# A change to a kernel

A Trainium2 kernel in raw Bass. Each change is traced through the code before it is run; then its result is given, and at the end why.

## The inputs

From the reference program:

~~~python
D_MODEL = 2048
BATCH = 1
SEQ = 256
DEPTH = 1
GRID_W = 64
MIX_WIDTH = D_MODEL
CONV_WIDTH = MIX_WIDTH // 2
NA_HEADS = 16
NA_HEAD_DIM = (MIX_WIDTH - CONV_WIDTH) // NA_HEADS
NA_WIDTH = NA_HEADS * NA_HEAD_DIM
CONV_KERNEL = 31
WIN_ROWS_MAX = 8
WIN_COLS = 16
D_FF = 4 * D_MODEL
IN_COLS = 2 * CONV_WIDTH + 3 * NA_WIDTH
RMS_EPS = 1e-6
LN_EPS = 1e-5
NEG_INF = -1e30
H_A = 8
DQK_A = 128
DV_A = 256
D_A = H_A * DV_A
QK_A = H_A * DQK_A
CHUNK = 64
CONV_K = 4
H_B = 16
D_NOPE = 128
D_ROPE = 64
D_HQK = D_NOPE + D_ROPE
D_VB = 128
D_B = H_B * D_VB
Q_LORA = 512
KV_LORA = 512
Q_BLOCK = 128
ROPE_THETA = 10000.0
EPS = 1e-6
NEG_INF_2 = -1e30
SPLIT_SIZES = (QK_A, QK_A, D_A, D_A, H_A, H_A, D_A, Q_LORA, KV_LORA, D_ROPE, D_B, D_MODEL, D_MODEL)
N_IN = sum(SPLIT_SIZES)
_drawn_inputs = setup_inputs
def setup_inputs(seed=0):
    out = dict(first_inputs(seed))
    for name, value in second_inputs(seed + 1).items():
        if name != "x":
            out[name + "_2"] = value
    return out
def setup_inputs(seed=0):
    import zlib
    import numpy as np
    out = dict(_drawn_inputs(seed))
    spreads = {}
    factors = {'b_dw': 4.26,
     'conv_ln_b': 7.153,
     'rpb': 8.0,
     'norm_g_2': 8.0,
     'mlstm_norm_g_2': 8.0,
     'q_lat_g_2': 8.0,
     'kv_lat_g_2': 8.0,
     'q_norm_g_2': 8.0,
     'k_norm_g_2': 8.0}
    for name, (base, spread) in spreads.items():
        noise = np.random.default_rng([zlib.crc32(name.encode()), seed]).standard_normal(out[name].shape)
        drawn = base * np.exp(spread * noise) if base else spread * noise
        out[name] = __import__('jax').numpy.asarray(drawn.astype(out[name].dtype))
    for name, factor in factors.items():
        out[name] = (out[name] * factor).astype(out[name].dtype)
    return out
~~~

## The kernel

This version passes the check below. Parts that the changes do not touch are left out, as marked.

~~~python
from contextlib import ExitStack
from dataclasses import dataclass
import numpy as np
import concourse.bass as bass
from concourse import mybir
F32 = mybir.dt.float32
F32R = mybir.dt.float32r
I32 = mybir.dt.int32
ALU = mybir.AluOpType
ACT = mybir.ActivationFunctionType
AX = mybir.AxisListType
P = 128
NB = 512
# ... lines 14 to 26 left out
C_ID, C_MASK, C_MASKT, C_INVF = 0, 128, 512, 640
# ... lines 28 to 44 left out
    def add(*a, **k):
        out.append(Stripe(*a, **k))
# ... lines 47 to 112 left out
        s.first, s.last, s.pair = u, u + s.kts // s.per - 1, i % 2
# ... lines 114 to 117 left out
        self.part, self.slot = part, -2
# ... lines 119 to 121 left out
class Later:
    def __init__(self, earlier, base):
        later = isinstance(earlier, Later)
        self.sem, self.base = (earlier.sem, earlier.base + base) if later else (earlier, base)
class Waits:
    def __init__(self, engine):
        self.engine, self.past = engine, {}
    def wait_ge(self, sem, value):
        if isinstance(sem, Later):
            sem, value = sem.sem, sem.base + value
        if value > self.past.get(sem.name, 0):
            self.engine.wait_ge(sem, value)
            self.past[sem.name] = value
# ... lines 135 to 141 left out
def two_blocks(nc, d, out):
    with ExitStack() as ctx:
        def sb(name, shape, dt=F32):
            return ctx.enter_context(nc.sbuf_tensor(name, shape, dt))
        def sem(name):
            return ctx.enter_context(nc.semaphore(name))
# ... lines 148 to 150 left out
        ta_hi, ta_lo = sb("ta_hi", [P, 16, 256], F32R), sb("ta_lo", [P, 16, 256], F32R)
# ... lines 152 to 156 left out
        CST = sb("cst", [P, NCST])
# ... lines 158 to 161 left out
        sps = [ctx.enter_context(nc.psum_tensor(f"s{i}", [P, NB], F32)) for i in range(4)]
        def ar(a, n):
            return AR[:, a - 4096:a - 4096 + n]
        def vec(name, i=0, n=1, parts=P):
            a = VEC[name][0] + i
            return VC[0:parts, a:a + n]
# ... lines 168 to 175 left out
        ident = CST[:, C_ID:C_ID + P]
# ... lines 177 to 183 left out
        def E(name):
            return 2 * by[name].last + 1
# ... lines 186 to 201 left out
        XR = ar(4096, 4096).rearrange("p (t n) -> p t n", t=2)
# ... lines 203 to 230 left out
        RS = {}
# ... lines 232 to 239 left out
        na_mx, na_sm, na_rc = ([stat(2) for _ in range(4)] for _ in range(3))
        gqk = stat(1)
        uN, eN, kss = stat(16), stat(16), stat(2)
        ml_dn, ml_ss, ml_t1, ml_sc = ([stat(2) for _ in range(2)] for _ in range(4))
        lat_ss = [stat(2) for _ in range(2)]
        ssq, ssr, ssk = ([stat(16).rearrange("p (t h) -> p t h", t=2) for _ in range(2)] for _ in range(3))
        at_mx, at_nb, at_sm, at_rc = ([stat(2) for _ in range(3)] for _ in range(4))
# ... lines 247 to 253 left out
        d_gs = [sem(f"d_gs{i}") for i in range(4)]
        d_ly, d_lg = [sem(f"d_ly{i}") for i in range(2)], [sem(f"d_lg{i}") for i in range(2)]
        d_lx = [sem(f"d_lx{i}") for i in range(4)]
        d_out = sem("d_out")
# ... lines 258 to 264 stand in the diff
            "up_t", "sm_t", "row_t", "row_n", "ml_s", "ml_o", "ml_t")
        act_own, x_h, x_sq, gate_t, a_c, u_c, cv0, qk_e, qk_c = sems(
            "act_own", "x_h", "x_sq", "gate_t", "a_c", "u_c", "cv0", "qk_e", "qk_c")
        v_e, na_e, na_tc, na_x, ya_h, ln_c, ln_z, ln_th, yc_h = sems(
# ... lines 269 to 275 left out
        rs_in, r_half, dve_own, x_l, u_d, cv, upad, na_m, na_r = sems(
            "rs_in", "r_half", "dve_own", "x_l", "u_d", "cv", "upad", "na_m", "na_r")
        ya_l, ln_b, ln_n, ln_y, yc_l, mx_b, mx_a, x_a, up_s, up_l = sems(
            "ya_l", "ln_b", "ln_n", "ln_y", "yc_l", "mx_b", "mx_a", "x_a", "up_s", "up_l")
# ... lines 280 to 287 left out
        at_s = Later(na_s, 16)
        at_t = Later(na_t, 16)
        at_o = Later(na_o, 16)
        qk2_t = Later(qk_t, 8)
        uq_t = Later(qk2_t, 8)
        lat_t = Later(u_t, 4)
        qr_t = Later(ya_t, 4)
# ... lines 295 to 313 stand in the diff
        va_e = Later(ln_z, 4)
        oa_t = Later(ln_th, 4)
        ga_t = Later(gate_t, 2)
        za_e = Later(a_c, 2)
        zb_e = Later(za_e, 4)
        gb_t = Later(ga_t, 4)
        yb_m = Later(mx_a, 6)
        yb_s = Later(ln_y, 4)
        dn_q = Later(mx_q, 8)
        out_a = Later(ln_b, 4)
        ORDER = ["r0", "ln", "mix0", "mix1", "x1", "dn0", "dn1", "x2", *(f"ml{h}" for h in range(8)), "lat0", "lat1", "q0", "k00", "k01",
                 "q1", "k10", "k11"]
        RSI = {n: i + 1 for i, n in enumerate(ORDER)}
        def ready(q, st, kt, t):
            n, p = st.name, kt // 2
            if st.T == "A":
                a = 0 if st.weight == "w_in" else X1 if st.weight == "w_up" else X2
# ... lines 331 to 340 stand in the diff
            elif n[0:3] == "mix":
                q.wait_ge(ya_h, p - 3)
                q.wait_ge(ya_l, p - 3)
            elif n[0:4] == "down":
                q.wait_ge(up_h, 4 * int(n[4]) + p % 4 + 1)
                q.wait_ge(up_l, 4 * int(n[4]) + p % 4 + 1)
            elif n[0:2] == "ya":
                q.wait_ge(ml_h, p + 1)
                q.wait_ge(ml_l, p + 1)
            elif n[0:2] == "yb":
# ... lines 351 to 381 left out
        B1, B2 = by["up00"].first, by["qk20"].first
# ... lines 383 to 388 left out
        def slots_and_splits():
            at = {}
            for v in range(NU):
                at.setdefault(2 * v - 9 if v < RING else done_slot(v - RING), []).append(v)
            return [(slot, at.get(slot, [])) for slot in range(-9, total_slots)]
        LN = E("v1") + 2
        NA0 = [E("v0") - 4 + 6 * i for i in range(8)] + [E("v1") + (-4, 0, 12, 16, 20, 24, 28, 32)[i] for i in range(8)]
        YA0 = [NA0[7] + 8, NA0[15] + 8]
        LNS = [LN, LN, LN + 1, LN + 1, LN + 4, LN + 4, LN + 6, LN + 6]
# ... lines 398 to 406 left out
        use = [(E(f"a{k // 2}") + 6 + k % 2, "u", k) for k in range(4)]
        use += [(E(("q0", "k0", "q1", "k1")[k // 2]) + 2 + k % 2, "qk", k) for k in range(8)]
        use += [(LNS[k], "ln", k) for k in range(8)]
# ... lines 410 to 413 left out
        use += [(E(f"uqn{k // 4}{k // 2 % 2}") + 2 + 2 * (k % 2), "uq", k) for k in range(8)]
        use += [(E(f"ukn{k // 4}{k // 2 % 2}") + 8 + 2 * (k % 2), "uk", k) for k in range(8)]
        use += [(E(f"ukn{k // 2}1") + 13 + k % 2, "kr", k) for k in range(4)]
        use += [(AO0[k // 2] + 2 * (k % 2), "ao", k) for k in range(8)]
# ... lines 418 to 424 stand in the diff
            empty = {b: [] for b in range(4)}
            def bank(b, *until):
                for s, v in empty[b]:
                    q.wait_ge(s, v)
                empty[b] = list(until)
                return sps[b]
            def turn(b, src, pair):
                for k in range(2):
                    for t in range(2):
                        c = (2 * pair + k) * P
                        ins = e.transpose(b[:, k * 256 + t * P:k * 256 + (t + 1) * P], src[:, t, c:c + P], ident)
                return ins
            def dense(u, j, tiles=(0, 1)):
                st = unit_of[u]
                kt = st.t0 + (u - st.first) * st.per + j
                c = st.cols
                first, last = u == st.first and j == 0, u == st.last and j == st.per - 1
# ... lines 442 to 446 left out
                for t in tiles:
                    ready(q, st, kt, t)
                hi, lo = (ta_hi, ta_lo) if st.T == "A" else (tb_hi, tb_lo)
# ... lines 450 to 509 left out
            def ya_side():
                for n in range(2):
                    for pair in range(2):
                        yield YA0[n] + 2 * pair
                        b = bank(TBK["ya", 2 * n + pair], (ya_h, 2 * n + pair + 1), (ya_l, 2 * n + pair + 1))
                        q.wait_ge(na_x, 8 * (n + 1))
                        turn(b, SG[2 + n], pair).then_inc(ya_t, 1)
            def ln_side():
                for g in range(4):
                    yield LNS[g]
                    t, hf = g // 2, g % 2
                    b = bank(TBK["ln", g], (ln_b, g + 1))
                    q.wait_ge(cv, 240)
                    for k in range(4):
                        ins = e.transpose(b[:, k * P:(k + 1) * P], CV[:, 4 * hf + k, t * P:(t + 1) * P], ident)
                    ins.then_inc(ln_t, 1)
                for pair in range(4):
                    yield LNS[4 + pair]
                    b = bank(TBK["ln", 4 + pair], (ln_z, pair + 1))
                    q.wait_ge(ln_n, 1)
                    turn(b, LNN, pair).then_inc(ln2_t, 1)
# ... lines 531 to 542 stand in the diff
                        yield E(f"up{i // 2}{i % 2}") + 3 + pair
                        k = 2 * i + pair
                        b = bank(k % 4, (up_h, k + 1), (up_l, k + 1))
                        q.wait_ge(up_s, i + 1)
                        turn(b, SG[i % 4], pair).then_inc(up_t, 1)
            def qk2_side():
                for n in range(4):
                    for pair in range(2):
                        yield E(f"qk2{n}") + 2 + 4 * pair
                        b = bank(TBK["qk2", 2 * n + pair], (qk2_p, 2 * n + pair + 1))
                        q.wait_ge(qk2_e, n + 1)
                        turn(b, SG[(0, 2, 3, 0)[n]], pair).then_inc(qk2_t.sem, 1)
            def row_side():
                yield E("small") + 6
                b = bank(0, (sm_c, 1))
                q.wait_ge(sm_e, 1)
                for t in range(2):
                    ins = e.transpose(b[:, 80 * t:80 * t + 80], STG[1][0:80, t * P:(t + 1) * P], ident[0:80, 0:80])
                ins.then_inc(sm_t, 1)
                yield E("small") + 10
                b = bank(1, (row_i, 1))
                q.wait_ge(sm_c, 1)
                for g in range(2):
                    for t in range(2):
                        ins = e.matmul(b[0:8, g * 256 + t * P:g * 256 + (t + 1) * P], SM[:, t, 8 * g:8 * g + 8], ident,
# ... lines 568 to 678 left out
            def y_side():
                for n in range(4):
                    for pair in range(2):
# ... lines 682 to 685 left out
                        turn(b, SG[2 + n % 2], pair).then_inc(yt_t.sem, 1)
# ... lines 687 to 710 left out
        def act(e):
# ... lines 712 to 714 left out
            def square_sum(src, into, s, value):
                if junk_at[0] is not None:
                    q.wait_ge(*junk_at[0])
                e.activation(junk[:, 0:src.shape[1]], src, ACT.Square, accum_out=into).then_inc(s.sem if isinstance(s, Later) else s, 1)
                junk_at[0] = (s, value)
# ... lines 720 to 735 left out
            def split(u):
# ... lines 737 to 740 left out
                e.activation(whi[u % RING][:, 0:n], raw[u % RAW][:, 0:n], ACT.Copy).then_inc(s_hi, 1)
            def x_side():
                for p in range(8):
# ... lines 744 to 746 left out
                    for k in range(2):
                        ins = e.activation(ta_hi[:, 2 * p + k, :], XT[:, 2 * p + k, :], ACT.Copy,
                                           scale=vec("pre_mix_g", 2 * p + k))
                    ins.then_inc(x_h, 1)
# ... lines 751 to 764 left out
            def u_side():
                for n in range(2):
                    for pair in range(2):
# ... lines 768 to 770 left out
                        e.activation(UT[:, ct:ct + 2, 15:271], two(b), ACT.Copy).then_inc(u_c, 1)
# ... lines 772 to 775 left out
                    for ct in range(4 * n, 4 * n + 4):
                        e.activation(CV[:, ct, :], UT[:, ct, 0:256], ACT.Identity, scale=vec("w_dw", ct * 31),
                                     bias=vec("b_dw", ct)).then_inc(cv0, 1)
            def qk_side():
                for m, name in enumerate(("q0", "k0", "q1", "k1")):
                    yield E(name)
                    q.wait_ge(s_mm, mm_of(name))
                    q.wait_ge(rs_out, RSI["r0"])
# ... lines 784 to 787 left out
                    copy_scaled(by[name], SG[m % 2], RS["r0"][1]).then_inc(qk_e, 1)
                    for pair in range(2):
# ... lines 790 to 792 left out
                        q.wait_ge(x_sq, 8)
                        e.activation((KT1 if m % 2 else QT1)[:, ct:ct + 2, :], two(b), ACT.Copy,
                                     scale=1.0 if m % 2 else 0.125).then_inc(qk_c, 1)
            def v_side():
                for n in range(2):
                    yield E(f"v{n}")
                    q.wait_ge(s_mm, mm_of(f"v{n}"))
                    q.wait_ge(rs_out, RSI["r0"])
                    copy_scaled(by[f"v{n}"], V1[:, :, n * 512:(n + 1) * 512], RS["r0"][1]).then_inc(v_e, 1)
            def na_side():
                parts = [(NA0[i], "e", i) for i in range(16)] + [(NA0[i] + 4, "c", i) for i in range(16)]
                for slot, part, i in sorted(parts + [(NA0[i] + 6, "x", i) for i in range(16)]):
# ... lines 805 to 814 left out
                    elif part == "c":
# ... lines 816 to 818 left out
                        e.activation(na_tb[i % 2], sps[1][:, :], ACT.Copy).then_inc(na_tc, 1)
                    else:
# ... lines 821 to 824 left out
                        for h in range(2):
                            ins = e.activation(SG[2 + n][:, it, c0 + 64 * h:c0 + 64 * h + 64],
                                               sps[1][:, h * P + 64 * h:h * P + 64 * h + 64], ACT.Copy,
                                               scale=na_rc[k][:, h:h + 1])
# ... lines 829 to 836 left out
            def ln_side():
                for g in range(4):
# ... lines 839 to 842 left out
                    e.activation(LNN[:, t, hf * 512:(hf + 1) * 512], sps[b][:, :], ACT.Copy).then_inc(ln_c, 1)
                for two_at in (0, 2):
                    yield LNS[4 + two_at]
                    for pair in (two_at, two_at + 1):
# ... lines 847 to 852 left out
                        for k in range(2):
                            ct = 2 * pair + k
                            ins = e.activation(z[:, k * 256:(k + 1) * 256], sps[b][:, k * 256:(k + 1) * 256], ACT.Identity,
                                               scale=vec("ln_g", ct), bias=vec("ln_b", ct))
                        ins.then_inc(ln_z, 1)
                        q.wait_ge(ln_z, pair + 1)
                        e.activation(z[:, 512:1024], z[:, 0:512], ACT.Tanh, scale=0.5).then_inc(ln_th, 1)
                    for pair in (two_at, two_at + 1):
                        z = STG[pair % 2]
                        q.wait_ge(ln_y, pair + 1)
                        e.activation(tb_hi[:, 2 * pair:2 * pair + 2, :], z[:, 0:512].rearrange("p (k n) -> p k n", k=2),
                                     ACT.Copy, scale=0.5).then_inc(yc_h, 1)
            def mix_side():
                for n in range(4):
# ... lines 867 to 871 left out
                    elif n == 2:
# ... lines 873 to 876 left out
                for n in range(2):
                    yield E(f"mixq{n}")
                    q.wait_ge(mx_a, n + 1)
                    for t in range(2):
                        square_sum(FN[:, t, n * 512:(n + 1) * 512], mix_ss[:, 2 * n + t:2 * n + t + 1], mx_q, 2 * n + t + 1)
            def norm_side(b, base, last, added, squared, ss_of, gname, ss):
                def squares(t):
                    for m, n in enumerate(last):
                        k = len(last) * t + m
                        q.wait_ge(added[0], added[1] + k + 1)
                        square_sum(FN[:, t, n * 512:(n + 1) * 512], ss_of[:, 2 * n + t:2 * n + t + 1], squared[0],
# ... lines 888 to 908 stand in the diff
                return ins
            def up_side():
                for i in range(16):
                    st = by[f"up{i // 2}{i % 2}"]
                    yield E(st.name)
                    q.wait_ge(s_mm, st.last + 1)
                    q.wait_ge(rs_out, RSI["x1"])
                    if i < 2:
                        q.wait_ge(yc_l, 3 + i)
                    elif i == 2:
                        q.wait_ge(mx_b, 4)
                    elif i == 3:
# ... lines 921 to 923 left out
                    for t in range(2):
                        ins = e.activation(SG[i % 4][:, t], gps[st.pair][t][:, :], ACT.Relu, scale=RS["x1"][1][:, t:t + 1])
# ... lines 926 to 932 left out
            def down_side():
                for n in range(4):
                    yield E(f"down0{n}")
                    q.wait_ge(s_mm, mm_of(f"down0{n}"))
                    q.wait_ge(x_a, 8)
# ... lines 938 to 949 left out
            def qk2_side():
                for n in range(4):
                    st, b = by[f"qk2{n}"], (0, 2, 3, 0)[n]
                    yield E(st.name)
                    q.wait_ge(s_mm, st.last + 1)
                    q.wait_ge(rs_out, RSI["x2"])
                    q.wait_ge(*((up_t, 32), (up_t, 32), (up_t, 32), (qk2_t, 2))[n])
                    copy_scaled(st, SG[b], RS["x2"][1]).then_inc(qk2_e, 1)
                    for pair in range(2):
# ... lines 959 to 962 left out
                        q.wait_ge(x_a, 16)
                        if k >= 2:
                            q.wait_ge(qk2_r, k - 1)
                        e.activation(pre[:, :, 3:259], two(bk), ACT.Copy).then_inc(qk2_p, 1)
# ... lines 967 to 969 left out
                        e.activation(pre[:, :, 3:259], QK2[:, ct:ct + 2, :], ACT.Tanh, scale=0.5).then_inc(qk2_th, 1)
            def row_side():
# ... lines 972 to 974 left out
                e.activation(STG[1][0:80, 0:256], gps[by["small"].pair][0][0:80, 0:256], ACT.Copy).then_inc(sm_e, 1)
                yield E("small") + 6
                q.wait_ge(sm_t, 1)
                q.wait_ge(rs_out, RSI["x2"])
# ... lines 979 to 988 left out
                q.wait_ge(act_own, own.then(e.activation(ab, ab, ACT.Exp, scale=-1.0)))
# ... lines 990 to 992 left out
                e.activation(ROWS[7], ROWS[7], ACT.Exp, scale=-1.0).then_inc(row_x, 1)
            def va_side():
                for n in range(4):
                    st = by[f"va{n}"]
                    yield E(st.name)
                    q.wait_ge(s_mm, st.last + 1)
                    q.wait_ge(rs_out, RSI["x2"])
                    q.wait_ge(x_a, 16)
                    for t in range(2):
                        ins = e.activation(V2[:, t, 2 * n:2 * n + 2, 0:256],
                                           gps[st.pair][t][:, :].rearrange("p (h n) -> p h n", h=2), ACT.Copy,
                                           scale=RS["x2"][1][:, t:t + 1])
# ... lines 1005 to 1024 left out
            def ml_side():
                for n in range(4):
# ... lines 1027 to 1030 left out
                    for slot, part, h in sorted(parts):
# ... lines 1032 to 1045 left out
                        else:
                            k = 2 * n + h
                            q.wait_ge(ml_t, k + 1)
                            q.wait_ge(s_mm, mm_of("down73"))
# ... lines 1050 to 1059 left out
            def lat_side():
                for w, name in enumerate(("cq", "ckv")):
# ... lines 1062 to 1064 left out
                    copy_scaled(by[name], SG[w], RS["x2"][1]).then_inc(lat_e, 1)
# ... lines 1066 to 1095 left out
            def uqr_side():
                for hf in range(2):
# ... lines 1098 to 1105 left out
                    for pair in range(2):
# ... lines 1107 to 1113 left out
                        e.activation(HQR[:, 2 * pair:2 * pair + 2, :], two(b), ACT.Copy).then_inc(qr_c.sem, 1)
            def uqn_side():
                for i in range(4):
                    st = by[f"uqn{i // 2}{i % 2}"]
                    yield E(st.name)
                    q.wait_ge(s_mm, st.last + 1)
# ... lines 1120 to 1122 left out
                    for pair in range(2):
# ... lines 1124 to 1131 left out
                        e.activation(HQT[:, c:c + 2, :], two(b), ACT.Copy, scale=gqk).then_inc(uq_c.sem, 1)
            def ukn_side():
                for i in range(4):
# ... lines 1135 to 1137 left out
                    q.wait_ge(s_mm, st.last + 1)
# ... lines 1139 to 1141 left out
            def key_side():
                for i in range(4):
                    hf, n = i // 2, i % 2
                    st = by[f"ukn{hf}{n}"]
                    for pair in range(2):
# ... lines 1147 to 1151 left out
                        e.activation(HKT[:, c:c + 2, :], two(b), ACT.Copy).then_inc(uk_c, 1)
# ... lines 1153 to 1161 left out
            def uv_side():
                for i in range(4):
                    st = by[f"uv{i // 2}{i % 2}"]
                    yield E(st.name)
                    q.wait_ge(s_mm, st.last + 1)
# ... lines 1167 to 1172 left out
            def at_side():
                parts = [(AT0[i], "e", i) for i in range(16)] + [(AT0[i] + 4, "c", i) for i in range(16)]
                for slot, part, i in sorted(parts):
# ... lines 1176 to 1178 left out
                    if part == "e":
                        q.wait_ge(at_b, i + 1)
                        for t, (a, z) in enumerate(((0, 128), (128, 384))):
                            ins = e.activation(pb[:, a:z], pb[:, a:z], ACT.Exp, bias=at_nb[i % 3][:, t:t + 1],
                                               scale=sc[:, t, h:h + 1], accum_out=at_sm[i % 3][:, t:t + 1])
                        ins.then_inc(at_e.sem, 1)
                    else:
# ... lines 1186 to 1188 left out
                        e.activation(at_tb[i % 3], sps[1][:, 0:384], ACT.Copy).then_inc(at_c.sem, 1)
# ... lines 1190 to 1197 left out
            def y_side():
                for n in range(4):
                    for pair in range(2):
                        yield E(f"yb1{n}") + 3 + pair
                        k = 2 * n + pair
                        q.wait_ge(yt_t, k + 1)
                        q.wait_ge(s_mm, mm_of("gb3"))
                        turn_hi(ta_hi, 4 * n + 2 * pair, k % 4, 0.5).then_inc(yt_h.sem, 1)
            e.dma_start(CST[:, :], d["cst"]).then_inc(d_cst, 16)
            e.dma_start(VC[:, :], d["vec"]).then_inc(d_vec, 16)
# ... lines 1208 to 1222 left out
        def dve(e):
# ... lines 1224 to 1227 left out
            def low(u):
# ... lines 1229 to 1233 left out
                e.tensor_tensor(l, r, h.bitcast(F32), ALU.subtract).then_inc(s_lo, 1)
# ... lines 1235 to 1245 left out
            def mean_of(ss4, ss, name):
                q.wait_ge(dve_own, own.then(e.tensor_reduce(ss, ss4.rearrange("p (c t) -> p t c", t=2), AX.X, ALU.add)))
                e.tensor_scalar(RS[name][0], ss, 1.0 / 2048, 1e-6, ALU.mult, ALU.add).then_inc(rs_in, 1)
            def x_side():
                for p in range(8):
                    yield 2 * p - 9
                    q.wait_ge(x_h, p + 1)
                    for k in range(2):
                        kt = 2 * p + k
                        ins = e.scalar_tensor_tensor(ta_lo[:, kt, :], XT[:, kt, :], vec("pre_mix_g", kt),
                                                     ta_hi[:, kt, :].bitcast(F32), ALU.mult, ALU.subtract)
                    ins.then_inc(x_l, 1)
                yield 13
                q.wait_ge(x_sq, 8)
                mean_of(ss4_x, ss_x, "r0")
                yield E("gate0")
                q.wait_ge(x_l, 8)
                e.memset(UT[:, :, 0:15], 0.0)
                e.memset(UT[:, :, 271:286], 0.0).then_inc(upad, 1)
                q.wait_ge(rs_out, RSI["r0"])
                e.tensor_scalar(r0h, RS["r0"][1], 0.5, None, ALU.mult).then_inc(r_half, 1)
# ... lines 1267 to 1312 left out
            def ln_side():
                for g in range(4):
# ... lines 1315 to 1317 left out
                    e.bn_stats(ln6[t][:, 6 * hf:6 * hf + 6], sps[TBK["ln", g]][:, :]).then_inc(ln_b, 1)
# ... lines 1319 to 1323 left out
                    ins = e.tensor_scalar(RS["ln"][0][:, t:t + 1], lnmv[t][:, 1:2], 1e-5, None, ALU.add)
                ins.then_inc(rs_in, 1)
                q.wait_ge(rs_out, RSI["ln"])
                for t in range(2):
                    ins = e.tensor_scalar(LNN[:, t], LNN[:, t], lnmv[t][:, 0:1], RS["ln"][1][:, t:t + 1], ALU.subtract, ALU.mult)
                ins.then_inc(ln_n, 1)
                for two_at in (0, 2):
# ... lines 1331 to 1336 left out
                    for pair in (two_at, two_at + 1):
                        z = STG[pair % 2][:, 0:512].rearrange("p (k n) -> p k n", k=2)
                        q.wait_ge(yc_h, pair + 1)
                        e.scalar_tensor_tensor(tb_lo[:, 2 * pair:2 * pair + 2, :], z, 0.5,
                                               tb_hi[:, 2 * pair:2 * pair + 2, :].bitcast(F32), ALU.mult,
                                               ALU.subtract).then_inc(yc_l, 1)
            def gain(n, tiles=(0, 1)):
                for t in tiles:
                    f = FN[:, t, n * 512:(n + 1) * 512]
                    ins = e.tensor_tensor(f, f, PG[:, n * 512:(n + 1) * 512], ALU.mult)
                return own.then(ins)
            def add_psum(st, n, tiles=(0, 1)):
                for t in tiles:
                    f = FN[:, t, n * 512:(n + 1) * 512]
# ... lines 1351 to 1357 stand in the diff
                        k = len(last) * t + m
                        if t == 0:
                            q.wait_ge(half_mm, halves + m + 1)
                        else:
                            q.wait_ge(s_mm, st.last + 1)
                        if names[0] == "mixq":
                            q.wait_ge(mx_b, n + 1)
                        else:
                            q.wait_ge(dn_a, 24 + n)
                        add_psum(st, n, (t,)).then_inc(added[0], 1)
# ... lines 1368 to 1417 stand in the diff
                    st = by[f"mixc{n}"]
                    yield E(st.name)
                    q.wait_ge(s_mm, st.last + 1)
                    q.wait_ge(mx_c, n + 1)
# ... lines 1422 to 1425 left out
                gained = [0]
                for n in range(2):
                    st = by[f"mixq{n}"]
                    yield E(st.name)
                    q.wait_ge(s_mm, st.last + 1)
# ... lines 1431 to 1436 left out
                    gained[0] = gain(n)
                yield from norm_side(B1, X1, (2, 3), (mx_a, 2), (mx_q, 4), 0, ("mixq", "mix"), mix_ss, "pre_mlp_g",
                                     (x1_ss, ss_x1, "x1"), gained)
# ... lines 1440 to 1450 left out
            def down_side():
                gained = [0]
                for c in range(1, 8):
                    for n in range(4 if c < 7 else 3):
                        st = by[f"down{c}{n}"]
                        yield E(st.name)
                        q.wait_ge(s_mm, st.last + 1)
# ... lines 1458 to 1470 left out
                q.wait_ge(rs_out, RSI["x2"])
                e.tensor_scalar(r2h, RS["x2"][1], 0.5, None, ALU.mult).then_inc(r_half, 1)
# ... lines 1473 to 1506 left out
            def qk2_side():
                yield E("qk20") - 2
                q.wait_ge(x_a, 16)
# ... lines 1510 to 1512 left out
                for n in range(4):
                    for pair in range(2):
                        yield E(f"qk2{n}") + 2 + 4 * pair
                        p, ct = 2 * n + pair, 4 * n + 2 * pair
# ... lines 1517 to 1523 stand in the diff
                                w, src, o = vec("conv_w", (ct + k) * 4 + m), pre[:, k, m:m + 256], QK2[:, ct + k, :]
                                if m == 0:
                                    ins = e.tensor_scalar(o, src, w, None, ALU.mult)
                                else:
# ... lines 1528 to 1534 left out
            def row_side():
                li, fp, ab, lf, F, u, M, en, one = ROWS
                gb = vec("gb", 0, 2, 8)
                yield E("small") + 8
                q.wait_ge(x_a, 16)
                ones = own.then(e.memset(one, 1.0))
                kr, gk = SM[:, :, 16:80], vec("gkr", 0, 64)
# ... lines 1542 to 1554 left out
                e.tensor_scalar(fp, sps[1][0:8, 256:512], gb[:, 1:2], None, ALU.add).then_inc(row_i, 1)
# ... lines 1556 to 1558 left out
                q.wait_ge(dve_own, own.then(e.scalar_tensor_tensor(lf, fp, 0.0, ab, ALU.min, ALU.subtract)))
                q.wait_ge(dve_own, ones)
                q.wait_ge(dve_own, own.then(e.tensor_tensor_scan(F, one, lf, 0.0, ALU.mult, ALU.add)))
                q.wait_ge(dve_own, own.then(e.tensor_tensor(u, li, F, ALU.subtract)))
# ... lines 1563 to 1567 left out
                e.tensor_copy(eN, sps[0][:, 16:32]).then_inc(row_d, 1)
# ... lines 1569 to 1576 left out
            def ml_side():
                mk = CST[:, C_MASKT:C_MASKT + P].unsqueeze(1).to_broadcast([P, 2, P])
                for n in range(4):
# ... lines 1580 to 1583 left out
                    for slot, part, h in sorted(parts):
                        yield slot
                        i = h % 2
                        t1, sc, dn, ss = ml_t1[i], ml_sc[i], ml_dn[i], ml_ss[i]
                        if part == "a":
# ... lines 1589 to 1592 left out
                            e.tensor_tensor(E3[:, 0:3:2, :], mk, sps[1][:, 0:256].rearrange("p (c n) -> p c n", c=2),
                                            ALU.subtract).then_inc(ml_a, 1)
# ... lines 1595 to 1600 left out
                        elif part == "x":
# ... lines 1602 to 1612 left out
                            q.wait_ge(dve_own, own.then(e.tensor_tensor(t1, t1, ss, ALU.mult)))
# ... lines 1614 to 1626 left out
            def ya2_side():
                for n in range(4):
                    st, b = by[f"ya{n}"], SG[2 + n % 2]
                    yield E(st.name)
                    q.wait_ge(s_mm, st.last + 1)
# ... lines 1632 to 1660 left out
            squares = []
            def head_squares(b, heads, into, s, value):
                if squares:
                    q.wait_ge(*squares.pop())
# ... lines 1665 to 1710 left out
            def ukn_side():
                for i in range(4):
# ... lines 1713 to 1728 left out
                    if n == 1:
                        yield E(st.name) + 8
                        q.wait_ge(krope, 1)
                        q.wait_ge(*squares.pop())
# ... lines 1733 to 1739 left out
            def at_side():
                parts = [(AT0[i], "m", i) for i in range(16)] + [(AT0[i], "r", i) for i in range(16)]
                for slot, part, i in sorted(parts + [(AT0[i] + 6, "x", i) for i in range(16)]):
# ... lines 1743 to 1745 left out
                    if part == "m":
# ... lines 1747 to 1750 left out
                        e.tensor_tensor(pb, sps[0][:, 0:384], CST[:, C_MASK:C_MASK + 384], ALU.add).then_inc(at_m.sem, 1)
# ... lines 1752 to 1779 left out
            def y_side():
                for part in range(2):
                    for n in range(4):
# ... lines 1783 to 1785 left out
                        q.wait_ge(s_mm, st.last + 1)
# ... lines 1787 to 1793 left out
                        if part == 1:
                            for pair in range(2):
                                yield E(st.name) + 3 + pair
                                i = 2 * n + pair
                                q.wait_ge(yt_h, i + 1)
                                e.scalar_tensor_tensor(ta_lo[:, 2 * i:2 * i + 2, :], two(i % 4), 0.5,
                                                       ta_hi[:, 2 * i:2 * i + 2, :].bitcast(F32), ALU.mult,
                                                       ALU.subtract).then_inc(yt_l.sem, 1)
            def out_side():
                for n in range(4):
                    st, x = by[f"out{n}"], SG[OUT[n]]
                    for t in range(2):
                        if n < 3:
                            yield E(st.name)
                            q.wait_ge(s_mm, st.last + 1)
# ... lines 1809 to 1817 left out
            own.then(e.tensor_tensor(gqk, vec("gqn"), vec("gkn"), ALU.mult))
# ... lines 1819 to 1822 left out
            for slot, units in slots_and_splits():
                for g in sides:
                    g.upto(slot)
# ... lines 1826 to 1829 left out
        def pool(e):
            q = Waits(e)
            before = []
            def alone(ins, s, value):
                ins.then_inc(s, 1)
                before.append((s, value))
            def last_done():
# ... lines 1837 to 1844 stand in the diff
                    yield at[name]
                    v, r = RS[name]
                    q.wait_ge(rs_in, i + 1)
                    last_done()
                    alone(e.tensor_tensor(r, v, half[:, 0:v.shape[1]], ALU.pow), rs_out, i + 1)
            def km_side():
                for pr in range(8):
# ... lines 1852 to 1857 left out
                    for k, (p, c) in enumerate(((0, 0), (64, 256))):
# ... lines 1859 to 1866 left out
            def x_side():
# ... lines 1868 to 1870 left out
                for c in range(4):
                    e.dma_start(XR[:, :, c * 512:(c + 1) * 512], xd[:, :, c * 512:(c + 1) * 512]).then_inc(d_xr, 16)
# ... lines 1873 to 1882 left out
            for slot in range(total_slots):
                for g in sides:
                    g.upto(slot)
            for g in sides:
                g.upto(END)
        def sync(e):
# ... lines 1889 to 1900 left out
                return d[name][n].rearrange("p (t n) -> p t n", t=2)
            def gain_side():
                yield E("down10")
                q.wait_ge(x_a, 8)
# ... lines 1905 to 1912 stand in the diff
                    yield E(f"ya{n}")
                    q.wait_ge(ya_y, n + 1)
                    e.dma_start(kept("ys", n), SG[2 + n % 2]).then_inc(d_ys[n], 16)
                for n in range(4):
# ... lines 1917 to 1919 left out
            def y_side():
                for k in range(8):
# ... lines 1922 to 1933 left out
                    elif k in (4, 5):
                        q.wait_ge(d_ys[k - 2], 32)
                    elif k > 5:
                        q.wait_ge(yt_t, 2 * (k - 6) + 2)
# ... lines 1938 to 1974 left out
        def _(eng):
            sync(eng)
        @block.scalar
        def _(eng):
            act(eng)
        @block.vector
        def _(eng):
            dve(eng)
        @block.gpsimd
        def _(eng):
            pool(eng)
        @block.tensor
        def _(eng):
# ... lines 1988 to 2073 left out
~~~

## The check

Each version is built for the chip and then run in the instruction-level simulator with its race detector on. The run must end, and the outputs must be finite and agree with the reference within bounds. A version can fail by a data race, a semaphore race, a deadlock, NaN or inf, wrong values, a read of memory that it has not written, or a refusal by the build. The simulator fills memory that was never written with NaN and refuses most reads of bytes that still belong to an earlier tile.

## Change 1, to the kernel above

~~~diff
--- before.py
+++ after.py
@@ -258,7 +258,7 @@
         s_hi, s_lo, s_mm, half_mm = sem("w_hi"), sem("w_lo"), sem("mm_unit"), sem("half_mm")
         def sems(*names):
             return (sem(n) for n in names)
-        X1, X2 = 8, 16
+        X1, X2 = 8, 24
         x_t, u_t, qk_t, na_s, na_t, na_o, ya_t, ln_t, ln2_t = sems(
             "x_t", "u_t", "qk_t", "na_s", "na_t", "na_o", "ya_t", "ln_t", "ln2_t")
         up_t, sm_t, row_t, row_n, ml_s, ml_o, ml_t = sems(
@@ -295,19 +295,19 @@
         kr_t = Later(ln_t, 4)
         uk_t = Later(ln2_t, 4)
         ao_t = Later(up_t, 32)
-        yt_t = Later(x_t, 16)
+        yt_t = Later(x_t, 32)
         at_e = Later(na_e, 16)
         at_c = Later(na_tc, 16)
         uq_e = Later(qk_e, 4)
         uq_c = Later(qk_c, 8)
-        yt_h = Later(x_h, 24)
+        yt_h = Later(x_h, 40)
         lat_h = Later(ya_h, 4)
         qr_c = Later(u_c, 4)
         ao_h = Later(up_h, 32)
         uk_e = Later(ln_c, 4)
         at_m = Later(na_m, 16)
         at_r = Later(na_r, 16)
-        yt_l = Later(x_l, 24)
+        yt_l = Later(x_l, 40)
         lat_l = Later(ya_l, 4)
         ao_l = Later(up_l, 32)
         uv_e = Later(v_e, 2)
@@ -331,10 +331,12 @@
                 if st.weight == "w_out_2":
                     q.wait_ge(yt_h, p + 1)
                     q.wait_ge(yt_l, p + 1)
+                elif a:
+                    q.wait_ge(x_h, a + 2 * NORM_AT[t, p // 2] + p % 2 + 1)
+                    q.wait_ge(x_l, a + 2 * NORM_AT[t, p // 2] + p % 2 + 1)
                 else:
-                    i = 4 * t + p // 2 if a else p
-                    q.wait_ge(x_h, a + i + 1)
-                    q.wait_ge(x_l, a + i + 1)
+                    q.wait_ge(x_h, p + 1)
+                    q.wait_ge(x_l, p + 1)
             elif n[0:4] == "mixc":
                 q.wait_ge(yc_h, p + 1)
                 q.wait_ge(yc_l, p + 1)
@@ -418,7 +420,8 @@
         TBK = {(name, k): 2 + i % 2 for i, (_, name, k) in enumerate(sorted(use))}
         UK, GB = (2, 3, 2, 3), (0, 1, 0, 1)
         OUT = (4, 0, 1, 2)
-        NORM_TURNS = ((0, 0, -1), (0, 1, -1), (0, 2, -1), (0, 3, 0), (1, 0, 3), (1, 1, 3), (1, 2, 3), (1, 3, 4))
+        NORM_TURNS = ((0, 0, -2), (0, 1, -1), (1, 0, 2), (1, 1, 3), (0, 2, 5), (1, 2, 6), (0, 3, 8), (1, 3, 9))
+        NORM_AT = {(t, c): i for i, (t, c, _) in enumerate(NORM_TURNS)}
         GQK = 1
         def pe(e):
             q = Waits(e)
@@ -531,12 +534,14 @@
             def norm_side(b, base):
                 for t, c, slot in NORM_TURNS:
                     yield 2 * b + slot
-                    i, k = base - X1 + 4 * t + c, base + 4 * t + c
-                    s = bank(c, (x_h, k + 1), (x_l, k + 1))
-                    q.wait_ge(x_a, i + 1)
-                    for m in range(4):
-                        ins = e.transpose(s[:, m * P:(m + 1) * P], XR[:, t, (4 * c + m) * P:(4 * c + m + 1) * P], ident)
-                    ins.then_inc(x_t, 1)
+                    i = NORM_AT[t, c]
+                    q.wait_ge(x_a, (0 if base == X1 else 8) + i + 1)
+                    for k in (2 * i, 2 * i + 1):
+                        s = bank(k % 4, (x_h, base + k + 1), (x_l, base + k + 1))
+                        for m in range(2):
+                            n = (4 * c + 2 * (k % 2) + m) * P
+                            ins = e.transpose(s[:, m * P:(m + 1) * P], XR[:, t, n:n + P], ident)
+                        ins.then_inc(x_t, 1)
             def up_side():
                 for i in range(16):
                     for pair in range(2):
@@ -888,21 +893,23 @@
                                    squared[1] + k + 1)
                 yield 2 * b - 5
                 squares(0)
-                for t, c, slot in NORM_TURNS:
+                for i, (t, c, slot) in enumerate(NORM_TURNS):
                     yield 2 * b + slot
-                    q.wait_ge(x_t, base - X1 + 4 * t + c + 1)
+                    if i == 2:
+                        squares(1)
                     q.wait_ge(s_mm, mm_of("v1") if base == X1 else mm_of("up71"))
-                    for m in range(4):
-                        kt = 4 * c + m
-                        ins = e.activation(ta_hi[:, kt, t * P:(t + 1) * P], sps[c][:, m * P:(m + 1) * P], ACT.Copy,
-                                           scale=vec(gname, kt))
-                    ins.then_inc(x_h, 1)
-                    if (t, c) == (0, 0):
-                        squares(1)
+                    for k in (2 * i, 2 * i + 1):
+                        q.wait_ge(x_t, base - X1 + k + 1)
+                        for m in range(2):
+                            kt = 4 * c + 2 * (k % 2) + m
+                            ins = e.activation(ta_hi[:, kt, t * P:(t + 1) * P], sps[k % 4][:, m * P:(m + 1) * P], ACT.Copy,
+                                               scale=vec(gname, kt))
+                        ins.then_inc(x_h, 1)
                 for c in range(4):
-                    yield 2 * b + 6 + c
+                    yield 2 * b + 10 + c
                     for t in range(2):
-                        square_sum(XR[:, t, c * 512:(c + 1) * 512], ss[:, 2 * c + t:2 * c + t + 1], x_sq, base + 2 * c + t + 1)
+                        square_sum(XR[:, t, c * 512:(c + 1) * 512], ss[:, 2 * c + t:2 * c + t + 1], x_sq,
+                                   (8 if base == X1 else 16) + 2 * c + t + 1)
             def copy_scaled_one(st, dst):
                 for t in range(2):
                     ins = e.activation(dst[:, t], gps[st.pair][t][:, :], ACT.Copy)
@@ -1351,7 +1358,6 @@
                     ins = e.tensor_tensor(f, f, gps[st.pair][t][:, :], ALU.add)
                 return ins
             def norm_side(b, base, last, added, squared, halves, names, ss_of, gname, ss, gained):
-                a = base - X1
                 def finish(t):
                     for m, n in enumerate(last):
                         st = by[names[0] + str(n)]
@@ -1368,50 +1374,57 @@
                 def root(t):
                     q.wait_ge(squared[0], squared[1] + len(last) * (t + 1))
                     mean_of_tile(ss_of, t, names[1] + str(t))
-                    q.wait_ge(added[0], added[1] + len(last) * (t + 1))
-                    for n in last:
-                        gained[0] = gain(n, (t,))
                 def add(t, c):
                     xc, f = (v[:, t, c * 512:(c + 1) * 512] for v in (XR, FN))
+                    if c in last:
+                        q.wait_ge(added[0], added[1] + len(last) * (t + 1))
+                        gained[0] = gain(c, (t,))
                     q.wait_ge(rs_out, RSI[names[1] + str(t)])
                     q.wait_ge(dve_own, gained[0])
                     q.wait_ge(d_xr, 64)
                     e.scalar_tensor_tensor(xc, f, RS[names[1] + str(t)][1], xc, ALU.mult, ALU.add).then_inc(x_a, 1)
                 def low_of(t, c):
-                    q.wait_ge(x_h, base + 4 * t + c + 1)
-                    for m in range(4):
-                        kt = 4 * c + m
-                        ins = e.scalar_tensor_tensor(ta_lo[:, kt, t * P:(t + 1) * P], sps[c][:, m * P:(m + 1) * P],
-                                                     vec(gname, kt), ta_hi[:, kt, t * P:(t + 1) * P].bitcast(F32), ALU.mult,
-                                                     ALU.subtract)
-                    ins.then_inc(x_l, 1)
+                    for k in (2 * NORM_AT[t, c], 2 * NORM_AT[t, c] + 1):
+                        q.wait_ge(x_h, base + k + 1)
+                        for m in range(2):
+                            kt = 4 * c + 2 * (k % 2) + m
+                            ins = e.scalar_tensor_tensor(ta_lo[:, kt, t * P:(t + 1) * P], sps[k % 4][:, m * P:(m + 1) * P],
+                                                         vec(gname, kt), ta_hi[:, kt, t * P:(t + 1) * P].bitcast(F32),
+                                                         ALU.mult, ALU.subtract)
+                        ins.then_inc(x_l, 1)
                 yield 2 * b - 5
                 finish(0)
                 root(0)
+                yield 2 * b - 4
                 add(0, 0)
                 add(0, 1)
                 yield 2 * b - 3
-                add(0, 2)
-                add(0, 3)
+                low_of(0, 0)
                 yield 2 * b - 1
-                low_of(0, 0)
                 finish(1)
                 low_of(0, 1)
                 root(1)
+                yield 2 * b
+                add(1, 0)
+                add(1, 1)
+                yield 2 * b + 2
+                low_of(1, 0)
+                add(0, 2)
+                yield 2 * b + 3
+                low_of(1, 1)
+                add(1, 2)
+                yield 2 * b + 5
                 low_of(0, 2)
-                yield 2 * b
+                add(0, 3)
+                yield 2 * b + 6
+                low_of(1, 2)
+                add(1, 3)
+                yield 2 * b + 8
                 low_of(0, 3)
-                add(1, 0)
-                yield 2 * b + 1
-                for c in range(1, 4):
-                    add(1, c)
-                yield 2 * b + 3
-                for c in range(3):
-                    low_of(1, c)
-                yield 2 * b + 4
+                yield 2 * b + 9
                 low_of(1, 3)
-                yield 2 * b + 9
-                q.wait_ge(x_sq, base + 8)
+                yield 2 * b + 13
+                q.wait_ge(x_sq, 16 if base == X1 else 24)
                 mean_of(*ss)
             def mix_side():
                 for n in range(4):
@@ -1517,7 +1530,7 @@
                         pre = PRE[p % 2]
                         q.wait_ge(qk2_p, p + 1)
                         q.wait_ge(dve_own, zeroed)
-                        q.wait_ge(x_sq, X2 + 8)
+                        q.wait_ge(x_sq, 24)
                         q.wait_ge(d_x2s, 64)
                         for m in range(4):
                             for k in range(2):
@@ -1837,8 +1850,8 @@
                 if before:
                     q.wait_ge(*before.pop())
             def root_side():
-                at = {"r0": 13, "ln": LN + 2, "mix0": 2 * B1 - 5, "mix1": 2 * B1 - 1, "x1": 2 * B1 + 9,
-                      "dn0": 2 * B2 - 5, "dn1": 2 * B2 - 1, "x2": 2 * B2 + 9,
+                at = {"r0": 13, "ln": LN + 2, "mix0": 2 * B1 - 5, "mix1": 2 * B1 - 1, "x1": 2 * B1 + 13,
+                      "dn0": 2 * B2 - 5, "dn1": 2 * B2 - 1, "x2": 2 * B2 + 13,
                       "lat0": E("cq"), "lat1": E("ckv"), "q0": E("uqn01"), "k00": E("ukn00"), "k01": E("ukn01"),
                       "q1": E("uqn11"), "k10": E("ukn10"), "k11": E("ukn11"), **{f"ml{h}": ML0[h] + 4 for h in range(8)}}
                 for i, name in enumerate(ORDER):
@@ -1905,8 +1918,8 @@
                 e.dma_start(PG, d["post_mlp_g"]).then_inc(d_pg2, 16)
             def x2_side():
                 for c in range(4):
-                    yield E("down73") + 3 * c
-                    q.wait_ge(x_a, 8 + 4 + c + 1)
+                    yield E("down73") + 4 + 3 * c
+                    q.wait_ge(x_a, 8 + NORM_AT[1, c] + 1)
                     e.dma_start(kept("x2s", c), XR[:, :, c * 512:(c + 1) * 512]).then_inc(d_x2s, 16)
             def spill_side():
                 for n in range(4):
~~~

### Trace

1. The hunks in order.
   - `X2` goes from 8+8 to 24.
   - The bases of `yt_t` (32), `yt_h` and `yt_l` (40) move.
   - `ready` takes `x_h`/`x_l` thresholds from `NORM_AT`.
   - `NORM_TURNS` gets a new order and new slots.
   - PE `norm_side` transposes half chunks into `sps[k % 4][:, 0:256]`.
   - ACT `norm_side` copies the halves; `squares(1)` moves to turn 2, and the XR squares move to 2b+10..13.
   - DVE `norm_side`: `gain` moves into `add`, and adds and lows are re-slotted.
   - DVE `qk2_side` waits `x_sq` 24.
   - Pool roots "x1"/"x2" move to 2B+13.
   - Sync `x2_side` has new slots and `x_a` values.

2. Counts. `x_side` increments `x_h` and `x_l` 8 times. Each norm now gives 8 turns of two, so norm 1 reaches 24 and norm 2 reaches 40. That matches `X2 = 24` and `Later(x_h, 40)`, `Later(x_l, 40)`. PE `x_t` goes to 16, then 32, matching `Later(x_t, 32)`. ACT waits `base - X1 + k + 1`: 1..16, then 17..32. `x_sq` still gains 8 per norm: 8, 16, 24. Its values `(8 if base == X1 else 16) + 2c + t + 1` end at 16 and 24, which the DVE waits and `qk2_side` use. No stale base is printed.

3. `x_a` order. DVE adds run (0,0),(0,1) at 2b-4; (1,0),(1,1) at 2b; (0,2) at 2b+2; (1,2) at 2b+3; (0,3) at 2b+5; (1,3) at 2b+6. `NORM_TURNS` lists exactly that order, so PE's `(0 if base == X1 else 8) + i + 1` names the right add. `x2_side` waits 8 + 3, 4, 6, 8 for c = 0..3. In each case (0,c) precedes (1,c), so both tiles of the chunk are final.

4. `ready`. Half k of turn i covers kt = 4c + 2(k%2) + m, and p = kt//2 = 2c + k%2. The threshold `a + 2 * NORM_AT[t, p // 2] + p % 2 + 1` is base + k + 1. Example t=1, p=5: c=2, i=5, k=11, threshold base+12. `Waits` drops lower thresholds; increments come in k order on ACT and on DVE, so a larger passed value covers them. `if a` is false only for `w_in`, where p+1 remains.

5. Banks. i=0 uses 0,1; i=1 uses 2,3; i=2 uses 0,1 again. The second `bank(0, ...)` waits `x_h` and `x_l` at base+1, so ACT and DVE have both left k=0. DVE reads a bank only after `q.wait_ge(x_h, base + k + 1)`, ACT's increment for the same k. Could ACT and DVE meet in one bank? ACT touches bank k%4 again only at k+4, after PE rewrote it behind `x_l`. The Trainium skill's PSUM page requires guarding by bank × quadrant, and this is guarding by whole bank. Later users such as `up_side` meet the same `empty` lists.

6. Same-tile overwrite. ACT writes `ta_hi` after `mm_of("v1")` or `mm_of("up71")`, still waited before the copies. `ta_lo` follows `x_h`, hence the same wait. No old matmul reads those bytes late.

7. `gain` inside `add`. Does it overwrite FN while ACT still squares it? `root(t)` waits `squared` first, and `root(0)` precedes `add(0,2)`, `root(1)` precedes `add(1,2)`. Does `add(0,0)` see an ungained chunk? For norm 1, chunks 0 and 1 were gained in `gained[0] = gain(n)` and chunks 2, 3 are in `last`, so each gets a gain in its own add, with `q.wait_ge(dve_own, gained[0])` after it. PG's reload waits `x_a` 8; the last add itself waited for the last gain, so PG is free then. The argument list for norm 2 is left out; the `c in last` test gains the same chunks as the old loop did.

8. Is there a cycle around `squares(1)`? DVE at 2b-1 runs `finish(1)`, `low_of(0, 1)`, then `root(1)`, which waits for ACT's tile-1 squares, now issued at ACT slot 2b+2. ACT before that does turn 1 (needs `x_t` 3,4; PE at 2b-1 needs `x_a` 2, from DVE 2b-4) and the weight splits of slots up to 2b+1. Those splits wait for released ring units, not printed in full. The squares then wait `added`, incremented by `finish(1)` ahead of the block. `squares(1)` comes before ACT waits `x_t` for i=2, so PE's `x_a` 3 is not needed first. Raw-weight recycling lies in left-out lines; DVE's lows through slot 2b-2 have issued, and only splits from 2b-1 on could lean on the blocked ones.

9. `low_of(0, 0)` at DVE 2b-3 waits for ACT 2b-2, which waits for PE 2b-2, which waits `x_a` 1 from DVE 2b-4. That add needs only `half_mm`, ACT's `squares(0)` and the pool root at 2b-5. The chain runs forward and closes.

10. Later DVE slots: `low_of(1, 0)` at 2b+2 needs PE 2b+2, whose `x_a` 3 came at 2b. i=4 at 2b+5 needs `x_a` 5 (2b+2) and `x_l` base+6 (2b+2). i=6 at 2b+8 needs `x_a` 7 and `x_l` base+10 (both 2b+5). i=7 at 2b+9 needs `x_a` 8 and `x_l` base+12 (both 2b+6). All producers are earlier.

11. Do dense matmuls ask for an operand before its turn on PE's own queue? The PE loop that orders tiles is left out. The old turns put tile 1 chunk 0 at 2b+3, so tile 1 must start after that. The new turns have (1,0),(1,1) by 2b+3. At two kt per unit, chunk 2 belongs to units b+4, b+5, nominally slots 2b+8..11, and its turns are at 2b+5 and 2b+6. Chunk 3 nominally starts at 2b+12, with turns at 2b+8, 2b+9. This fits a split order over four units; the unseen loop could contradict it only by running tile 0 deeper than that.

12. The statistics. With eight units, E("up00") = 2b+15, where ACT waits `rs_out` for "x1". Squares end at ACT 2b+13, with DVE mean and pool root at 2b+13, all before 2b+15. XR is complete, since ACT has waited all sixteen `x_t` by 2b+9. `x2_side` ends at 2b+12, before `qk2_side` waits `d_x2s` 64 at 2b+17. DVE's pad work at E("qk20")-2 = 2b+13 now sits beside the mean; the address of `junk` is left out, so no overlap is shown.

13. Operands: the transposes are the same 128×128 fp32 form into PSUM; the ACT and DVE instructions keep their shapes. Nothing new to refuse.

14. Weighing: counts, order and banks agree. The riskiest access is the reuse of banks 0 and 1 at i=2, closed by `bank(k % 4, (x_h, base + k + 1), (x_l, base + k + 1))`. What remains is a possible deadlock in the unprinted tile order or raw ring, with no printed line showing one. The forecast is a pass.

Verdict before the run: it passes the check (chance of passing: 80 in 100).

### Result

The version passed the check.

## Why change 1 passed

A near version failed with a data race:

~~~text
PsumBankConflict: PSUM bank conflict (core 0): DVE READ(s0) and the earlier Activation READ(s0) both use PSUM bank 4, partitions 0-31, and nothing orders them: the earlier instruction is Activation instruction #304 and engine DVE is only synchronized with Activation instructions through #302.
Prior Instruction I-3018 : ACT Activation out=[dt.float32r@ta_hi_set+768:[[4096, 128], [1, 128]]] in=[dt.float32@s0_set+384:[[512, 128], [1, 128]], 0, dt.float32@vc_set+19:[[540, 128], [1, 1]], 0] func=ActivationFunctionType.Copy  update:S[x_h]++1
[cut]
~~~

From that version to this one (the hunks that bear on the fault; 3 others are left out):

~~~diff
--- before.py
+++ after.py
@@ -535,10 +535,12 @@
                 for t, c, slot in NORM_TURNS:
                     yield 2 * b + slot
-                    i = (0 if base == X1 else 8) + NORM_AT[t, c]
-                    s = bank(NORM_AT[t, c] % 4, (x_h, base + 2 * NORM_AT[t, c] + 2), (x_l, base + 2 * NORM_AT[t, c] + 2))
-                    q.wait_ge(x_a, i + 1)
-                    for m in range(4):
-                        ins = e.transpose(s[:, m * P:(m + 1) * P], XR[:, t, (4 * c + m) * P:(4 * c + m + 1) * P], ident)
-                    ins.then_inc(x_t, 1)
+                    i = NORM_AT[t, c]
+                    q.wait_ge(x_a, (0 if base == X1 else 8) + i + 1)
+                    for k in (2 * i, 2 * i + 1):
+                        s = bank(k % 4, (x_h, base + k + 1), (x_l, base + k + 1))
+                        for m in range(2):
+                            n = (4 * c + 2 * (k % 2) + m) * P
+                            ins = e.transpose(s[:, m * P:(m + 1) * P], XR[:, t, n:n + P], ident)
+                        ins.then_inc(x_t, 1)
             def up_side():
                 for i in range(16):
@@ -896,12 +898,12 @@
                     if i == 2:
                         squares(1)
-                    q.wait_ge(x_t, (0 if base == X1 else 8) + i + 1)
                     q.wait_ge(s_mm, mm_of("v1") if base == X1 else mm_of("up71"))
-                    for m in range(4):
-                        kt = 4 * c + m
-                        ins = e.activation(ta_hi[:, kt, t * P:(t + 1) * P], sps[i % 4][:, m * P:(m + 1) * P], ACT.Copy,
-                                           scale=vec(gname, kt))
-                        if m % 2:
-                            ins.then_inc(x_h, 1)
+                    for k in (2 * i, 2 * i + 1):
+                        q.wait_ge(x_t, base - X1 + k + 1)
+                        for m in range(2):
+                            kt = 4 * c + 2 * (k % 2) + m
+                            ins = e.activation(ta_hi[:, kt, t * P:(t + 1) * P], sps[k % 4][:, m * P:(m + 1) * P], ACT.Copy,
+                                               scale=vec(gname, kt))
+                        ins.then_inc(x_h, 1)
                 for c in range(4):
                     yield 2 * b + 10 + c
@@ -1383,13 +1385,12 @@
                     e.scalar_tensor_tensor(xc, f, RS[names[1] + str(t)][1], xc, ALU.mult, ALU.add).then_inc(x_a, 1)
                 def low_of(t, c):
-                    i = NORM_AT[t, c]
-                    for m in range(4):
-                        kt = 4 * c + m
-                        q.wait_ge(x_h, base + 2 * i + m // 2 + 1)
-                        ins = e.scalar_tensor_tensor(ta_lo[:, kt, t * P:(t + 1) * P], sps[i % 4][:, m * P:(m + 1) * P],
-                                                     vec(gname, kt), ta_hi[:, kt, t * P:(t + 1) * P].bitcast(F32), ALU.mult,
-                                                     ALU.subtract)
-                        if m % 2:
-                            ins.then_inc(x_l, 1)
+                    for k in (2 * NORM_AT[t, c], 2 * NORM_AT[t, c] + 1):
+                        q.wait_ge(x_h, base + k + 1)
+                        for m in range(2):
+                            kt = 4 * c + 2 * (k % 2) + m
+                            ins = e.scalar_tensor_tensor(ta_lo[:, kt, t * P:(t + 1) * P], sps[k % 4][:, m * P:(m + 1) * P],
+                                                         vec(gname, kt), ta_hi[:, kt, t * P:(t + 1) * P].bitcast(F32),
+                                                         ALU.mult, ALU.subtract)
+                        ins.then_inc(x_l, 1)
                 yield 2 * b - 5
                 finish(0)
~~~

The easiest place to break was the hand-over from ACT to DVE of two half chunks. Both engines read each transposed half in PSUM, ACT for `ta_hi` and DVE for `ta_lo`.

The near version kept both halves in one bank, `sps[i % 4]`. ACT ran `if m % 2: ins.then_inc(x_h, 1)`, so the first increment came after m=1. DVE's `q.wait_ge(x_h, base + 2 * i + m // 2 + 1)` passed there while ACT still had m=2 and m=3 to read in that bank. The message fits: the unordered ACT read, #304, is at `s0_set+384`, which is 3 × 128 (m=3), and DVE was synchronized only through #302, two instructions earlier (m=1).

The rule comes from the message and from the Trainium skill's PSUM page: two engines may not be in one bank and quadrant at once, two reads at disjoint columns included.

The passing version gives each half its own bank. PE uses `bank(k % 4, ...)`, ACT and DVE use `sps[k % 4]`, and `q.wait_ge(x_h, base + k + 1)` is met only after ACT's last read of that half. ACT then moves to the next bank. It returns to this one at k+4, after PE's `bank` has waited `x_l` for k.

On a chip. No chip run of this version is shown, and a pass in the simulator leaves that open.

The trace in hindsight. The forecast was right. Step 5 decided it: it asks whether ACT and DVE can meet in one bank and closes that with `q.wait_ge(x_h, base + k + 1)`. Step 14 ranks PE's reuse of banks 0 and 1 as riskier, while the near run failed on the ACT–DVE pair.

Step 9 is false in "That add needs only `half_mm`, ACT's `squares(0)` and the pool root": `add` also waits `dve_own` and `q.wait_ge(d_xr, 64)`, and `finish` waits `mx_b` or `dn_a`. The chain still closes.

Step 8 rested on the left-out raw and weight rings, step 11 on the left-out tile order and an assumed two kt per unit, and step 12 on the left-out `junk` address. The pass settles those doubts for this simulated run only.

To carry over. When a per-bank semaphore increment is split into finer pieces, check that the producer of each increment has finished with the whole PSUM bank in that quadrant, not only with the columns the waiter reads; otherwise give each piece its own bank.
